# A change to a kernel

A Trainium2 kernel in Tile. Each change is traced through the code before it is run; then its result is given, and at the end why.

## The inputs

From the reference program:

~~~python
D_MODEL = 2048
BATCH = 1
SEQ = 256
DEPTH = 1
MIX_WIDTH = D_MODEL
GDN_HEADS = 8
GDN_HEAD_DIM = 128
GDN_WIDTH = GDN_HEADS * GDN_HEAD_DIM
GDN_CONV = 4
GDN_CHUNK = 64
MOBA_HEADS = 8
MOBA_HEAD_DIM = (MIX_WIDTH - GDN_WIDTH) // MOBA_HEADS
MOBA_WIDTH = MOBA_HEADS * MOBA_HEAD_DIM
MOBA_BLOCK = 256
MOBA_TOPK = 3
MOBA_Q_CHUNK = 32
ROPE_DIM = MOBA_HEAD_DIM // 4
ROPE_THETA = 500000.0
D_FF = 256 * ((8 * D_MODEL // 3 + 255) // 256)
N_MOD = 9
NORM_EPS = 1e-6
IN_COLS = 4 * GDN_WIDTH + 2 * GDN_HEADS + 3 * MOBA_WIDTH
kernel_name = "hymba_gdn_moba_macaron_adaln_block"
_drawn_inputs = setup_inputs
def setup_inputs(seed: int = 0) -> dict:
    key = jax.random.key(seed)
    ks = jax.random.split(key, 24)
    f32 = jnp.float32
    def dense(k, fan_in, shape, gain=1.0):
        return jax.random.normal(k, shape, f32) * (gain * fan_in ** -0.5)
    def gain_vec(k, n):
        return 1.0 + 0.1 * jax.random.normal(k, (DEPTH, n), f32)
    x = jax.random.normal(ks[0], (BATCH, SEQ, D_MODEL), f32)
    c = jax.random.normal(ks[1], (BATCH, D_MODEL), f32)
    w_ada = dense(ks[2], D_MODEL, (DEPTH, D_MODEL, N_MOD * D_MODEL), 0.5)
    b_ada = 0.02 * jax.random.normal(ks[3], (DEPTH, N_MOD * D_MODEL), f32)
    ffn1_pre_g = gain_vec(ks[4], D_MODEL)
    ffn1_post_g = gain_vec(ks[5], D_MODEL)
    ffn1_w_gate = dense(ks[6], D_MODEL, (DEPTH, D_MODEL, D_FF))
    ffn1_w_up = dense(ks[7], D_MODEL, (DEPTH, D_MODEL, D_FF))
    ffn1_w_down = dense(ks[8], D_FF, (DEPTH, D_FF, D_MODEL))
    mix_pre_g = gain_vec(ks[9], D_MODEL)
    mix_post_g = gain_vec(ks[10], D_MODEL)
    w_in = dense(ks[11], D_MODEL, (DEPTH, D_MODEL, IN_COLS))
    gdn_conv_w = dense(ks[12], GDN_CONV, (DEPTH, GDN_CONV, 3 * GDN_WIDTH))
    gdn_a_log = jnp.log(jax.random.uniform(ks[13], (DEPTH, GDN_HEADS), f32, 1.0, 16.0))
    dt = jnp.exp(jax.random.uniform(ks[14], (DEPTH, GDN_HEADS), f32, math.log(1e-3), math.log(1e-1)))
    gdn_dt_bias = dt + jnp.log(-jnp.expm1(-dt))
    gdn_norm_g = gain_vec(ks[15], GDN_HEAD_DIM)
    w_out = dense(ks[16], MIX_WIDTH, (DEPTH, MIX_WIDTH, D_MODEL))
    ffn2_pre_g = gain_vec(ks[17], D_MODEL)
    ffn2_post_g = gain_vec(ks[18], D_MODEL)
    ffn2_w_gate = dense(ks[19], D_MODEL, (DEPTH, D_MODEL, D_FF))
    ffn2_w_up = dense(ks[20], D_MODEL, (DEPTH, D_MODEL, D_FF))
    ffn2_w_down = dense(ks[21], D_FF, (DEPTH, D_FF, D_MODEL))
    return {"x": x, "c": c, "w_ada": w_ada, "b_ada": b_ada,
            "ffn1_pre_g": ffn1_pre_g, "ffn1_post_g": ffn1_post_g,
            "ffn1_w_gate": ffn1_w_gate, "ffn1_w_up": ffn1_w_up, "ffn1_w_down": ffn1_w_down,
            "mix_pre_g": mix_pre_g, "mix_post_g": mix_post_g, "w_in": w_in,
            "gdn_conv_w": gdn_conv_w, "gdn_a_log": gdn_a_log, "gdn_dt_bias": gdn_dt_bias,
            "gdn_norm_g": gdn_norm_g, "w_out": w_out,
            "ffn2_pre_g": ffn2_pre_g, "ffn2_post_g": ffn2_post_g,
            "ffn2_w_gate": ffn2_w_gate, "ffn2_w_up": ffn2_w_up, "ffn2_w_down": ffn2_w_down}
def setup_inputs(seed=0):
    import zlib
    import numpy as np
    out = dict(_drawn_inputs(seed))
    spreads = {}
    factors = {'ffn1_post_g': 3.39, 'ffn2_pre_g': 2.877, 'ffn2_post_g': 3.993}
    for name, (base, spread) in spreads.items():
        noise = np.random.default_rng([zlib.crc32(name.encode()), seed]).standard_normal(out[name].shape)
        drawn = base * np.exp(spread * noise) if base else spread * noise
        out[name] = jnp.asarray(drawn.astype(out[name].dtype))
    for name, factor in factors.items():
        out[name] = (out[name] * factor).astype(out[name].dtype)
    return out
~~~

## The kernel

This version passes the check below. Parts that the changes do not touch are left out, as marked.

~~~python
from contextlib import ExitStack, nullcontext
import numpy as np
import concourse.bass as bass
import concourse.bacc as bacc
import concourse.tile as tile
from concourse import bass_utils, mybir
# ... lines 7 to 12 stand in the diff
PSUM = bass.MemoryType.PSUM
P = 128
SEQ = 256
NT = SEQ // P
D = 2048
KC = D // P
NF = 5632 // 512
PARTS = (range(0, 4), range(4, 8), range(8, NF))
W2 = 2 * P
EPS = 1e-6
SCALE = 128.0 ** -0.5
NEG = -1e30
MAGIC1 = float(0x5F3759DF)
MAGIC = float(0x5F3759DF - (3 << 23) - (1 << 31))
LEAD = 14
STEPS = ((0, 2), (2, 5), (5, 8), (8, 12), (12, 16))
FIRST = 2
DRAIN, EARLY = 2, 1
FILL1, FILL2, FILL3 = 0.52, 0.78, 0.2
RB, WB = 4, 4
# ... lines 33 to 39 stand in the diff
C_Z, C_AB, C_MQ, C_MK, C_MV = 3072, 4096, 4112, 5136, 6160
def constants():
    i = np.arange(P)
    f = np.float32
    c = {}
    c["ident"] = np.eye(P)
    c["ones"] = np.ones((P, P))
    c["tri"] = (i[:, None] <= i[None, :])
    c["emask"] = np.where(i[:, None] <= i[None, :], 0.0, NEG)
    c["m1"] = ((i[None, :] % 2 == 1) & (i[:, None] == i[None, :] - 1))
    for s in LEVELS:
        c[f"m{s}"] = ((i[:, None] // s) % 2 == 1) & (i[None, :] // s == i[:, None] // s - 1)
    sm = np.where(i[None, :] <= i[:, None], 0.0, NEG)
    c["smask"] = np.concatenate([sm, np.zeros((P, P)), sm], axis=1)
    inv = 500000.0 ** (-np.arange(0, 32, 2, dtype=np.float32) / np.float32(32))
# ... lines 55 to 67 stand in the diff
        self.nc, self.tc, self.dr = nc, tc, dr
        self.jobs, self.credit = [], 0.0
        self.queues = ([], [], [])
        self.done = {}
    def step(self):
        for q in self.queues:
            while q:
                if next(q[0], True):
                    q.pop(0)
# ... lines 77 to 81 left out
    def split(self, src, hi, lo):
        self.nc.scalar.copy(hi, src)
        self.nc.vector.tensor_tensor(lo, src, hi.bitcast(F32), op=ALU.subtract)
    def wtile(self, src):
        rows, cols = src.shape
        n, h = rows // P, 1024 // cols
        out = []
        for k in range(0, n, h):
            m = min(h, n - k)
            t = self.rawp.tile([P, h, cols], F32, name="raw", tag="raw")[:, :m]
            self.nc.sync.dma_start(t, src[k * P:(k + m) * P].rearrange("(c p) n -> p c n", p=P))
            hi = self.wp.tile([P, h, cols], F32R, name="whi", tag="whi")[:, :m]
            lo = self.wp.tile([P, h, cols], F32R, name="wlo", tag="wlo")[:, :m]
            self.split(t, hi, lo)
            out.append((hi, lo))
# ... lines 97 to 103 left out
    def unit(self, acc, rows, src, col, stat, pair=False):
        rows = list(rows)
        groups = [[r] for r in rows[:-2]] + ([rows[-2:]] if pair else [[r] for r in rows[-2:]])
        for g in groups:
            ws = [self.wtile(src[r * 512:(r + 1) * 512, col:col + 512]) for r in g]
            for t in range(NT):
                s = slice(t * P, (t + 1) * P)
                for r, w in zip(g, ws):
                    for c in range(4):
                        hi, lo = stat(r * 4 + c)
                        self.mm = self.prod(acc[t], (hi[:, s], lo[:, s]), w(c), r == rows[0] and c == 0,
                                            r == rows[-1] and c == 3)
                self.step()
    def bank(self, kind, shape):
        b = self.banks[kind]
        b.append(b.pop(0))
        return self.psum.tile(shape, F32, name=kind, tag=b[-1], bufs=4 if b[-1] == "acc" else 2)
    def new_acc(self, tag=None):
        if tag:
            self.banks["acc"] = [tag] * 2
        return [self.bank("acc", [P, 512]) for _ in range(NT)]
    def h_at(self, k):
        return self.hT[k // 4][0][:, k % 4], self.hT[k // 4][1][:, k % 4]
    def fill(self):
        if self.jobs:
            self.credit += self.rate
            while self.credit >= 1 and self.jobs:
                self.credit -= 1
                self.jobs.pop(0)()
    def after(self, eng):
        done = self.done.pop(eng, None)
        return self.tc.issue_after(done.ins) if done else nullcontext()
# ... lines 136 to 224 stand in the diff
            for c in range(4):
                nc.tensor.matmul(ps[:, c], self.k("ones"), dg[:, c], start=True, stop=True)
            nc.scalar.copy(G, ps.rearrange("p c n -> p (c n)"))
# ... lines 228 to 233 stand in the diff
        v.tensor_scalar(out.bitcast(I32), t.bitcast(I32), 1, None, op0=ALU.logical_shift_right)
        v.tensor_scalar(out.bitcast(I32), out.bitcast(I32), -1.0, MAGIC, op0=ALU.mult, op1=ALU.add)
        for a2 in (64.0, 16.0, 4.0):
            v.scalar_tensor_tensor(u, out, a2, out, op0=ALU.mult, op1=ALU.mult)
            v.tensor_tensor(u, u, t, op=ALU.mult)
            last = v.scalar_tensor_tensor(out, u, 3.0, out, op0=ALU.subtract, op1=ALU.mult)
        return last
    def rsqrt1(self, out, t, tag):
        v = self.nc.vector
        u, tq = (self.sm.tile([P, 1], F32, name="rq_" + n, tag=tag + n) for n in "uq")
        v.tensor_scalar(out.bitcast(I32), t.bitcast(I32), 1, None, op0=ALU.logical_shift_right)
        v.tensor_scalar(out.bitcast(I32), out.bitcast(I32), -1.0, MAGIC1, op0=ALU.mult, op1=ALU.add)
        v.tensor_scalar(tq, t, -2.0 ** -13, None, op0=ALU.mult)
        for sc, c in ((t, 3.0), (t, 12.0), (tq, -3.0 / 32)):
            v.scalar_tensor_tensor(u, out, sc, out, op0=ALU.mult, op1=ALU.mult)
            last = v.scalar_tensor_tensor(out, u, c, out, op0=ALU.subtract, op1=ALU.mult)
        return last
    def rstd(self, parts, n, tag):
        s, r = (self.sm.tile([P, NT], F32, name=tag + m, tag=tag + m) for m in "sr")
        self.nc.vector.tensor_reduce(s, parts, axis=AX.X, op=ALU.add)
        self.nc.vector.tensor_scalar(s, s, 1.0 / n, EPS, op0=ALU.mult, op1=ALU.add)
# ... lines 255 to 260 left out
    def diag(self, dg, t, s, eng=None):
        if eng:
            return eng.activation(dg[:, t], self.k("ident"), AF.Copy, scale=s[:, t:t + 1])
        return self.nc.vector.tensor_scalar(dg[:, t], self.k("ident"), s[:, t:t + 1], None, op0=ALU.mult)
    def warm(self):
        h = self.hT[3][0]
        with self.tc.issue_after(self.mm.ins):
            ps = self.bank("ms", [P, 512])
            for n in range(WARM):
                self.nc.tensor.matmul(ps, h[:, 0, :P], h[:, 0:2], start=True, stop=True)
    def make_h(self, i, terms, ks, ts=range(NT)):
        nc = self.nc
        s = slice(ts[0] * P, (ts[-1] + 1) * P)
        for j in range(ks[0] // 2, ks[-1] // 2 + 1):
            kk = [k for k in ks if k // 2 == j]
            m = len(kk)
            full = self.tmp.tile([P, 2, SEQ], F32, name="hfull", **self.junk)
            ps = self.bank("ms", [P, 2, SEQ])
            for e, k in enumerate(kk):
                for t in ts:
                    out = ps[:, e, t * P:(t + 1) * P]
                    if len(terms[0]) == 1:
                        nc.tensor.transpose(out, terms[0][0](t, k), self.k("ident"))
                        continue
                    for n, (src, dg) in enumerate(terms):
                        nc.tensor.matmul(out, src(t, k), dg[:, t], start=n == 0, stop=n == len(terms) - 1)
            for e, k in enumerate(kk):
                act = nc.scalar.activation(full[:, e, s], ps[:, e, s], AF.Identity, bias=self.sh[i][:, k:k + 1],
                                           scale=self.d[i][:, k:k + 1])
            hi, lo = (a[:, kk[0] % 4:kk[0] % 4 + m, s] for a in self.hT[kk[0] // 4])
            nc.vector.tensor_copy(hi, full[:, :m, s])
            last = nc.vector.tensor_tensor(lo, full[:, :m, s], hi.bitcast(F32), op=ALU.subtract)
        return act, last
    def square_sum(self, src, acc):
        junk = self.tmp.tile([P, 512], F32, name="junk", **self.junk)
        self.nc.scalar.activation(junk, src, AF.Square, accum_out=acc)
    def stats(self):
        return self.sm.tile([P, 4, NT, 4], F32, name="stats", tag="stats")
# ... lines 299 to 303 left out
    def y_block(self, n, t, y, src, st, G, nxt):
# ... lines 305 to 309 left out
        v.tensor_tensor(y, src, G, op=ALU.mult)
        if nxt:
            junk = self.tmp.tile([P, 512], F32, name="junk", **self.junk)
            v.scalar_tensor_tensor(junk, y, 2.0, self.x[:, t, n * 512:(n + 1) * 512], op0=ALU.mult, op1=ALU.mult,
                                   accum_out=st[:, 1, t, n:n + 1])
            self.square_sum(y, st[:, 2, t, n:n + 1])
    def finish(self, i, ys, st, first=None):
# ... lines 317 to 321 left out
        def add(n, t):
            return v.scalar_tensor_tensor(x(n, t), ys[n][:, t], r[:, t:t + 1], x(n, t), op0=ALU.mult, op1=ALU.add)
        if first is None:
            r = self.sm.tile([P, NT], F32, name="ry", tag="ry")
            for t in range(NT):
# ... lines 327 to 331 left out
                for n in range(4):
                    if n == 3:
                        nc.gpsimd.tensor_tensor(ys[n][:, t], ys[n][:, t], self.G3, op=ALU.mult)
                    if t == 0 and n > 1:
                        u = self.tmp.tile([P, 512], F32, name="ry", tag="t4", bufs=2)
                        nc.scalar.activation(u, ys[n][:, t], AF.Copy, scale=rt)
                        nc.gpsimd.tensor_tensor(x(n, t), x(n, t), u, op=ALU.add)
                    else:
                        with self.tc.issue_after(self.tail.ins) if n == 1 and t == 0 else nullcontext():
                            add(n, t)
                    nc.sync.dma_start(self.dr["out"][t * P:(t + 1) * P, n * 512:(n + 1) * 512], x(n, t))
            return
        r, r2, rr = (self.sm.tile([P, NT], F32, name=m, tag=m) for m in ("fr", "fr2", "frr"))
        dg = self.tmp.tile([P, 2, NT, P], F32, name="dg", **self.junk)
        for t in range(NT):
            su, b = (self.sm.tile([P, 4], F32, name=m, tag=m) for m in ("su", "sb"))
            a = self.sm.tile([P, 1], F32, name="fa", tag="fa")
            rt = r[:, t:t + 1]
            v.tensor_reduce(su, st[:, :, t], axis=AX.X, op=ALU.add)
            v.tensor_scalar(a, su[:, 0:1], 1.0 / D, EPS, op0=ALU.mult, op1=ALU.add)
            self.rsqrt1(rt, a, "fu")
            v.tensor_scalar(b[:, 1:3], su[:, 1:3], 1.0 / D, None, op0=ALU.mult)
            v.tensor_scalar(b[:, 3:4], su[:, 3:4], 1.0 / D, EPS, op0=ALU.mult, op1=ALU.add)
            v.scalar_tensor_tensor(a, b[:, 2:3], rt, b[:, 1:2], op0=ALU.mult, op1=ALU.add)
            v.scalar_tensor_tensor(a, a, rt, b[:, 3:4], op0=ALU.mult, op1=ALU.add)
            v.tensor_scalar(a, a, EPS, None, op0=ALU.max)
            self.rsqrt1(r2[:, t:t + 1], a, "fu")
            done = v.tensor_tensor(rr[:, t:t + 1], rt, r2[:, t:t + 1], op=ALU.mult)
            self.diag(dg[:, 0], t, r2)
            act = self.diag(dg[:, 1], t, rr, nc.scalar)
        cut = lambda f: lambda t, k: f(t, k)[:, k % 4 * P:(k % 4 + 1) * P]
        xk = cut(lambda t, k: x(k // 4, t)), dg[:, 0]
        yk = cut(lambda t, k: ys[k // 4][:, t]), dg[:, 1]
# ... lines 365 to 368 left out
        src, col = first
        acc = self.new_acc("acc")
        ends, mms, w = {-1: (act, done)}, [], {}
        def held(*after):
            st = ExitStack()
            for i in after:
                st.enter_context(self.tc.issue_after(i.ins))
            return st
        def chunk(k, ts):
            n = k // 4
            if n and k % 4 == 0:
                with held(ends[k - 5][1]):
                    for t in range(NT):
                        add(n, t)
                        xs[t] = self.tmp.tile([P, 512], F32, name="xs", **self.gtag)
                        nc.scalar.activation(xs[t], x(n, t), AF.Copy, scale=r2[:, t:t + 1])
            with held(*mms[-1:]):
                ends[k] = self.make_h(i + 1, (xsk,) if n else (xk, yk), (k,), ts)
        def weights(p):
            with held(*ends[p * 2 - 1] if 0 < p < 4 else ()):
                w[p] = self.wtile(src[p * W2:(p + 1) * W2, col:col + 512])
        def products(k, ts):
            hi, lo = self.h_at(k)
            for t in ts:
                s = slice(t * P, (t + 1) * P)
                mm = self.prod(acc[t], (hi[:, s], lo[:, s]), w[k // 2](k % 2), k == 0, k == KC - 1)
            mms.append(mm)
        todo = [(k, (t,)) for t in range(NT) for k in range(APART)] + [(k, range(NT)) for k in range(APART, KC)]
        for m in range(len(todo) + 2):
            if m < len(todo):
                k, ts = todo[m]
                chunk(k, ts)
                if k % 2 == 0 and k // 2 not in w:
# ... lines 402 to 408 stand in the diff
        return acc
    def ffn(self, i, wg, wu, wd, start=None, first=None):
        nc = self.nc
        units = [(m, n) for n in range(NF) for m in "gu"]
        src = {"g": wg, "u": wu}
        gT = {}
        def product(u, acc, place=None):
            m, n = u
            if m == "g":
                gT[n] = sl = place or self.tmp.tile([P, NT, 512], F32, name="silu", tag="t4", bufs=2)
                for t in range(NT):
                    nc.scalar.activation(sl[:, t], acc[t], AF.Silu)
# ... lines 421 to 424 left out
        def turn(n):
            sl, pss = gT[n], []
            for j in range(2):
                ps = self.bank("ms", [P, 2, SEQ])
                for e in range(2):
                    for t in range(NT):
                        c = j * 2 + e
                        nc.tensor.transpose(ps[:, e, t * P:(t + 1) * P], sl[:, t, c * P:(c + 1) * P], self.k("ident"))
                pss.append(ps)
            hi = self.gp.tile([P, 4, SEQ], F32R, name="ghi", tag="ghi")
            lo = self.gp.tile([P, 4, SEQ], F32R, name="glo", tag="glo")
            for j, ps in enumerate(pss):
                jj = slice(j * 2, j * 2 + 2)
# ... lines 438 to 440 left out
        st = self.stats()
        lead = self.lead(units[:LEAD], src, start, product, turn) if start else ()
        for nth, blocks in enumerate(PARTS):
            for n in blocks:
# ... lines 445 to 448 left out
                for m in "gu":
                    acc, first = first or self.new_acc(), None
                    if (m, n) != units[0]:
                        self.unit(acc, range(4), src[m], n * 512, self.h_at)
# ... lines 453 to 457 left out
            if last and i < 2:
                self.queues[0].append(self.x_squares(st))
            for n in range(4):
                acc = self.new_acc()
                if last:
                    G = self.gate_rows(i, n)
                self.unit(acc, range(len(blocks)), wd[base * 512:], n * 512, stat, last and n == 3)
                if nth == 0:
                    ys[n] = self.tmp.tile([P, NT, 512], F32, name=f"y{n}", tag=f"y{n}")
                for t in range(NT):
# ... lines 468 to 471 left out
                    to = y if not last or i == n - 1 == 2 else self.tmp.tile([P, 512], F32, name="ysum", **self.junk)
                    self.tail = nc.vector.tensor_tensor(to, y, acc[t], op=ALU.add)
# ... lines 474 to 476 left out
    def lead(self, units, src, start, product, turn):
# ... lines 478 to 484 left out
        for nth, (k0, k1) in enumerate(STEPS):
# ... lines 486 to 491 left out
            for m, u in enumerate(units):
# ... lines 493 to 497 left out
                w = self.wtile(src[u[0]][k0 * P:k1 * P, u[1] * 512:(u[1] + 1) * 512])
                acc = kept.get(u) or self.new_acc("mix")
                first = u in part or k0 == 0
                for t in range(NT):
                    s = slice(t * P, (t + 1) * P)
                    for k in range(k0, k1):
                        hi, lo = self.h_at(k)
                        self.prod(acc[t], (hi[:, s], lo[:, s]), w(k - k0), first and k == k0,
                                  k == (k1 if u in part else KC) - 1)
                    if u in part:
                        pt = part[u][:, t]
                        if k0 == 0:
                            nc.scalar.copy(pt, acc[t])
                        else:
                            nc.vector.tensor_tensor(pt, pt, acc[t], op=ALU.add)
                if k1 == KC:
# ... lines 514 to 519 left out
    def tok_unit(self, col):
        acc = self.new_acc()
        self.unit(acc, range(4), self.dr["w_in"], col, self.h_at)
        return acc
    def conv_unit(self, which, half):
        nc = self.nc
        pre = self.tmp.tile([P, 4, SEQ], F32, name="qkv"[which] + "T", tag="b4", bufs=NB4)
        for c in range(4):
            col = which * 1024 + half * 512 + c * P
            w = self.wtile(self.dr["w_in"][:, col:col + P])
            ps = self.bank("acc", [P, SEQ])
            for k in range(KC):
                self.prod(ps, w(k), self.h_at(k), k == 0, k == KC - 1)
                if k % 8 == 7:
                    self.step()
            o = (which * 8 + half * 4 + c) * 4
            cw = lambda j: self.conv[:, o + j:o + j + 1]
            nc.scalar.activation(pre[:, c], ps, AF.Copy, scale=cw(3))
            for j in range(1, 4):
                nc.vector.scalar_tensor_tensor(pre[:, c, j:], ps[:, :SEQ - j], cw(3 - j), pre[:, c, j:],
                                               op0=ALU.mult, op1=ALU.add)
        nc.scalar.activation(pre, pre, AF.Silu)
        return pre
    def norm_sums(self, t, ss):
        nc = self.nc
        sq = self.tmp.tile([P, 4, SEQ], F32, name="sq", tag="b4", bufs=NB4)
        nc.scalar.activation(sq, t, AF.Square)
        for _ in range(LAG_SUMS):
            yield
        ps = self.bank("ms", [P, NT, 4])
        for u in range(NT):
            for c in range(4):
                nc.tensor.matmul(ps[:, u, c:c + 1], sq[:, c, u * P:(u + 1) * P], self.k("ones")[:, 0:1],
                                 start=True, stop=True)
        nc.vector.tensor_scalar(ss, ps, EPS, None, op0=ALU.add)
        yield
    def gates(self):
        nc = self.nc
        v = nc.vector
        one = lambda shp, n: self.yp.tile(shp, F32, name=n)
        S = [P, NT, 8]
# ... lines 561 to 567 stand in the diff
        yield
        ps = self.bank("ms", [P, SEQ])
        for k in range(KC):
            nc.tensor.matmul(ps[0:32], ab[:, k], self.h_at(k)[0], start=k == 0, stop=False, skip_group_check=True)
        for k in range(KC):
            nc.tensor.matmul(ps[0:16], ab[:, k, 0:16], self.h_at(k)[1], start=False, stop=k == KC - 1,
                             skip_group_check=True)
        r = self.tmp.tile([P, SEQ], F32, name="abT", tag="b2", bufs=NB2)[0:32]
        nc.scalar.copy(r, ps[0:32])
        yield
        ps = self.bank("ms", [P, NT, 32])
        for u in range(NT):
            nc.tensor.transpose(ps[:, u], r[:, u * P:(u + 1) * P], self.k("ident")[0:32, 0:32])
        ab2 = one([P, NT, 32], "ab2")
        nc.scalar.copy(ab2, ps)
        v.tensor_tensor(ab2[:, :, 0:16], ab2[:, :, 0:16], ab2[:, :, 16:32], op=ALU.add)
        ps = ab2
        yield
        v.tensor_tensor(t, ps[:, :, 0:8], adt[:, None, 8:16].to_broadcast(S), op=ALU.add)
        nc.scalar.activation(self.beta, ps[:, :, 8:16], AF.Exp, scale=-1.0)
        v.tensor_scalar(self.beta, self.beta, 1.0, None, op0=ALU.add)
# ... lines 589 to 591 left out
        last = nc.scalar.activation(e, e, AF.Exp, scale=-1.0)
        v.tensor_scalar(p, e, 2.0, None, op0=ALU.add)
# ... lines 594 to 597 left out
        for n in (13, 11, 9, 7, 5, 3):
            v.scalar_tensor_tensor(p, p, 1.0 / n, g, op0=ALU.add, op1=ALU.mult)
        v.scalar_tensor_tensor(e, p, 1.0, e, op0=ALU.add, op1=ALU.mult)
        v.tensor_scalar(t, t, 0.0, None, op0=ALU.max)
        v.scalar_tensor_tensor(t, e, 2.0, t, op0=ALU.mult, op1=ALU.add)
        with self.tc.issue_after(last.ins):
            nc.scalar.activation(adt[:, 0:8], adt[:, 0:8], AF.Exp)
        v.scalar_tensor_tensor(g, t, -1.0, adt[:, None, 0:8].to_broadcast(S), op0=ALU.mult, op1=ALU.mult)
        for _ in range(LAG_G):
            yield
        ps = self.bank("ms", S)
        for u in range(NT):
            nc.tensor.matmul(ps[:, u], self.k("tri"), g[:, u], start=True, stop=True)
        v.tensor_copy(G, ps)
        eG = one([P, 8], "eG")
        nc.scalar.activation(eG, G[:, 1], AF.Exp)
        self.g, self.G_, self.eG = g, G, eG
        yield
    def z_unit(self, half, z, acc=None):
        nc = self.nc
        acc = acc or self.tok_unit(C_Z + half * 512)
        for t in range(NT):
            nc.scalar.activation(z[:, t].rearrange("p h d -> p (h d)"), acc[t], AF.Silu)
            nc.vector.tensor_tensor(z[:, t], z[:, t], self.ng[:, None, :].to_broadcast([P, 4, P]), op=ALU.mult)
    def gdn(self, half, qT, kT, vT, ssq, ssk, o):
# ... lines 623 to 625 left out
        hs = slice(half * 4, half * 4 + 4)
        B4 = [P, 4, P]
        sm = lambda n, shp=(P, NT, 4): self.sm.tile(list(shp), F32, name=n, tag=n)
        b2 = lambda n: self.tmp.tile(B4, F32, name=n, tag="b2", bufs=NB2)
        ms = lambda: self.bank("ms", B4)
        bc = lambda a: a[:, :, None].to_broadcast(B4)
        ident = self.k("ident")
# ... lines 633 to 643 left out
        at = lambda t: lambda p: t[:, p]
        E, L, T, M, X = ([b2(n) for _ in range(NT)] for n in ("E", "L", "T", "M", "X"))
        for u in range(NT):
            gr = each(lambda p: self.g[:, u, half * 4 + p:half * 4 + p + 1].to_broadcast([P, P]),
# ... lines 648 to 650 left out
                v.scalar_tensor_tensor(E[u][:, p], gr[:, p], self.G_[:, u, h:h + 1], self.k("emask"),
                                       op0=ALU.subtract, op1=ALU.min)
# ... lines 653 to 671 left out
            v.tensor_tensor(T[u], T[u], self.kb("ident"), op=ALU.add)
# ... lines 673 to 695 left out
        ps = each(at(E[0]), at(w0))
# ... lines 697 to 738 left out
                nc.tensor.transpose(ps[:, p], o[:, u, p], self.k("ident"))
# ... lines 740 to 742 left out
    def rope_unit(self, col, name):
        nc = self.nc
        v = nc.vector
        acc = self.tok_unit(col)
        r = self.tmp.tile([P, NT, 4, P], F32, name=name + "r", tag="b4", bufs=NB4)
        for t in range(NT):
# ... lines 749 to 758 left out
            v.tensor_tensor(r[:, t, :, 16:32], u[:, 2], u[:, 3], op=ALU.add)
        return r
    def moba(self, half, raw, V):
# ... lines 762 to 764 left out
        hi, lo = self.yT[2 + half]
        part = (slice(0, P), slice(P, 3 * P))
        ident = self.k("ident")
        ms = lambda n: self.bank("ms", [P, n])
        b2 = lambda n: self.tmp.tile([P, 3 * P], F32, name=n, tag="b2", bufs=NB2)
        qk = []
        for r in raw:
            t = self.tmp.tile([P, 4, SEQ], F32, name="mt", tag="b4", bufs=NB4)
            for j in range(2):
                ps = self.bank("ms", [P, 2, SEQ])
                for e in range(2):
                    for u in range(NT):
                        nc.tensor.transpose(ps[:, e, u * P:(u + 1) * P], r[:, u, j * 2 + e], ident)
                nc.scalar.copy(t[:, j * 2:j * 2 + 2], ps)
            qk.append(t)
            yield
        kT, qT = qk
        st = [{} for _ in range(4)]
        def scores(p):
            ps = ms(3 * P)
# ... lines 785 to 787 left out
            v.tensor_tensor(s, ps, self.k("smask"), op=ALU.add)
            nb = st[p]["nb"] = self.sm.tile([P, 2], F32, name="nb", tag="nb")
            for t in range(NT):
                v.tensor_reduce(nb[:, t:t + 1], s[:, part[t]], axis=AX.X, op=ALU.max)
            v.tensor_scalar(nb, nb, -SCALE, None, op0=ALU.mult)
        def soft(p):
            s, nb = st[p]["s"], st[p]["nb"]
            den = self.sm.tile([P, 2], F32, name="den", tag="den")
            for t in range(NT):
                nc.scalar.activation(s[:, part[t]], s[:, part[t]], AF.Exp, bias=nb[:, t:t + 1], scale=SCALE,
                                     accum_out=den[:, t:t + 1])
# ... lines 799 to 801 left out
        def turn(p):
            s = st[p]["s"]
            ps = ms(3 * P)
            for b in range(3):
                nc.tensor.transpose(ps[:, b * P:(b + 1) * P], s[:, b * P:(b + 1) * P], ident)
            pt = st[p]["pt"] = b2("PT")
            nc.scalar.copy(pt, ps)
        def values(p):
            pt = st[p]["pt"]
            ps = ms(SEQ)
            mm(ps[:, 0:P], V[:, 0, p], pt[:, 0:P], start=True, stop=True)
            mm(ps[:, P:], V[:, 0, p], pt[:, P:2 * P], start=True, stop=False)
            mm(ps[:, P:], V[:, 1, p], pt[:, 2 * P:], start=False, stop=True)
            self.split(ps, hi[:, p], lo[:, p])
        stages = (scores, soft, turn, values)
        for n in range(4 + len(stages) - 1):
            for i, f in reversed(list(enumerate(stages))):
                if 0 <= n - i < 4:
                    f(n - i)
# ... lines 821 to 828 stand in the diff
        nc.gpsimd.dma_start(self.conv, self.dr["conv"])
        self.ng = self.yp.tile([P, P], F32, name="ng")
        nc.gpsimd.dma_start(self.ng, self.dr["ng"].broadcast_to([P, P]))
        t4 = lambda n: self.tmp.tile([P, NT, 4, P], F32, name=n, tag="b4", bufs=NB4)
        z0 = t4("z0")
        self.queues[0].append(self.gates())
        self.z_unit(0, z0, acc)
        qa, qb = self.queues[:2]
        for half in range(2):
            ssk, ssq = (self.sm.tile([P, NT, 4], F32, name="ss", tag="ss", bufs=4) for _ in range(2))
            kT = self.conv_unit(1, half)
            qb.append(self.norm_sums(kT, ssk))
            qT = self.conv_unit(0, half)
            qb.append(self.norm_sums(qT, ssq))
            vT = self.conv_unit(2, half)
            o = t4("o")
            qa.append(self.gdn(half, qT, kT, vT, ssq, ssk, o))
            if half == 0:
                qa.append(self.gdn_gate(0, o, z0))
        for half in range(2):
            kr = self.rope_unit(C_MK + half * 512, "k")
            qr = self.rope_unit(C_MQ + half * 512, "q")
            acc = self.tok_unit(C_MV + half * 512)
            V = t4("V")
            for t in range(NT):
                nc.scalar.copy(V[:, t].rearrange("p h d -> p (h d)"), acc[t])
            qb.append(self.moba(half, (kr, qr), V))
        z1 = t4("z1")
        self.z_unit(1, z1)
        qa.append(self.gdn_gate(1, o, z1))
        ys = []
        st = self.stats()
        qb.append(self.x_squares(st))
        stat = lambda k: (self.yT[k // 4][0][:, k % 4], self.yT[k // 4][1][:, k % 4])
        for n in range(4):
            acc = self.new_acc()
            G = self.gate_rows(1, n)
            self.unit(acc, (0, 2, 3, 1), self.dr["w_out"], n * 512, stat, n == 3)
            y = self.tmp.tile([P, NT, 512], F32, name=f"y{n}", tag="b4", bufs=NB4)
            ys.append(y)
            for t in range(NT):
                self.y_block(n, t, y[:, t], acc[t], st, G, True)
        return ys, st
    def pools(self, st, names):
        for n, (bufs, space) in names.items():
            kw = {"space": space} if space else {}
            setattr(self, n, st.enter_context(self.tc.tile_pool(name=n, bufs=bufs, reuse_waits="tile", **kw)))
    def run(self, stages=3):
        nc, tc, dr = self.nc, self.tc, self.dr
        with ExitStack() as st:
# ... lines 879 to 925 stand in the diff
                def h(k0, k1):
                    xs = self.tmp.tile([P, NT, 512], F32, name="xs", tag="t4", bufs=2)
                    for t in range(NT):
                        nc.scalar.activation(xs[:, t, :(k1 - k0) * P], self.x[:, t, k0 * P:k1 * P], AF.Copy,
                                             scale=r[:, t:t + 1])
                    self.make_h(0, ((lambda t, k: xs[:, t, (k - k0) * P:(k - k0 + 1) * P],),), range(k0, k1))
                start.h = h
                ys, st = self.ffn(0, dr["w1g"], dr["w1u"], dr["w1d"], start)
                acc = self.finish(0, ys, st, (dr["w_in"], C_Z) if stages > 1 else None)
                if stages == 1:
                    return
            with ExitStack() as s2:
                self.banks = {"acc": ["acc"], "ms": ["ms", "ms", "mix", "mix"]}
                self.pools(s2, {"yp": (1, None), "adap": (2, None), "tmp": (1, None)})
                self.junk = self.gtag = {"tag": "b2", "bufs": NB2}
                self.plan((5, 7, 6), FILL2)
                ys, st = self.mixer(acc)
                acc = self.finish(1, ys, st, (dr["w2g"], 0) if stages > 2 else None)
                if stages == 2:
# ... lines 945 to 963 stand in the diff
    a = np.ascontiguousarray
# ... lines 965 to 985 stand in the diff
    r = bass_utils.run_bass_kernel_spmd(nc, [ins], core_ids=[0])
    return r.results[0]["out"].reshape(1, SEQ, D)
~~~

## The check

Each version is built for the chip and then run in the instruction-level simulator with its race detector on. The run must end, and the outputs must be finite and agree with the reference within bounds. A version can fail by a data race, a semaphore race, a deadlock, NaN or inf, wrong values, a read of memory that it has not written, or a refusal by the build. The simulator fills memory that was never written with NaN and refuses most reads of bytes that still belong to an earlier tile. Tile gives a tile its slot at its first write; tiles of one tag take their slots in the order in which the code first writes them, while other ready work may be reordered; a deadlock over slots is found when the kernel is built.

## Change 1, to the kernel above

~~~diff
--- before.py
+++ after.py
@@ -7,6 +7,7 @@
 F32 = mybir.dt.float32
 F32R = mybir.dt.float32r
 I32 = mybir.dt.int32
+BF16 = mybir.dt.bfloat16
 AF = mybir.ActivationFunctionType
 ALU = mybir.AluOpType
 AX = mybir.AxisListType
@@ -33,7 +34,7 @@
 NB4, NB2 = 7, 12
 WARM = 18
 APART = 2
-OFF = 48
+OFF = 16
 LAG_G, LAG_ROWS, LAG_SUMS = 6, 2, 4
 BANKS6 = ["acc"] * 4 + ["mix"] * 2
 LEVELS = (2, 4, 8, 16, 32, 64)
@@ -55,13 +56,14 @@
     ang = np.arange(SEQ, dtype=np.float32)[:, None] * inv.astype(np.float32)[None, :]
     for n, v in (("cos", np.cos(ang)), ("sin", np.sin(ang))):
         c[n] = v.reshape(NT, P, 16).transpose(1, 0, 2).reshape(P, NT * 16)
-    off, cols, n = {}, [], 0
+    off, cols = {}, ([], [])
     for k, v in c.items():
-        off[k] = (n, v.shape[1])
-        n += v.shape[1]
-        cols.append(v.astype(f))
-    return np.ascontiguousarray(np.concatenate(cols, axis=1)), off
-CONST, COFF = constants()
+        m = k[0] == "m" or k in ("emask", "smask")
+        off[k] = (m, sum(w.shape[1] for w in cols[m]), v.shape[1])
+        cols[m].append(v.astype(f))
+    full, masks = (np.ascontiguousarray(np.concatenate(w, axis=1)) for w in cols)
+    return full, masks.astype(mybir.dt.np(BF16)), off
+CONST, MASKS, COFF = constants()
 NC = CONST.shape[1]
 class Layer:
     def __init__(self, nc, tc, dr):
@@ -136,89 +138,48 @@
     def drain(self):
         while self.jobs:
             self.jobs.pop(0)()
-    def ada_step(self, acc, srcs, k):
-        rows, cols = srcs[0].shape
-        n = rows // P
-        w = self.adap.tile([P, n, len(srcs), cols], F32, name="ada", tag="ada")
-        for v, src in enumerate(srcs):
-            self.nc.sync.dma_start(w[:, :, v], src.rearrange("(c p) n -> p c n", p=P))
-        for c in range(n):
-            s = self.sc[:, k + c:k + c + 1]
-            if k + c == 0:
-                with self.after("act"):
-                    self.nc.scalar.activation(acc, w[:, c], AF.Copy, scale=s)
-            else:
-                with self.after("dve"):
-                    self.nc.vector.scalar_tensor_tensor(acc, w[:, c], s, acc, op0=ALU.mult, op1=ALU.add)
-    def ada_jobs(self, v, done):
+    def ada_piece(self, acc, v, k, h):
+        w = self.adap.tile([P, D // 2], F32, name="ada", tag="ada")
+        r, cols = (v * KC + k) * P, slice(h * D // 2, (h + 1) * D // 2)
+        self.nc.sync.dma_start(w, self.dr["w_adaT"][r:r + P, cols])
+        with self.after("dve"):
+            self.nc.vector.scalar_tensor_tensor(w, w, 1.0, self.scb[:, cols], op0=ALU.mult, op1=ALU.mult,
+                                                accum_out=acc[:, h, k:k + 1])
+    def ada_jobs(self, v, ks, fin):
         st = {}
-        def job(half, k):
+        def job(k, h):
             def go():
-                if k == 0:
-                    st["acc"] = self.adap.tile([P, 1, 1024], F32, name="acc", tag="acc", bufs=1)
-                o = v * D + half * 1024
-                self.ada_step(st["acc"], [self.dr["w_ada"][k * P:(k + 1) * P, o:o + 1024]], k)
-                if k == KC - 1:
-                    done(range(half * 8, half * 8 + 8), st["acc"][:, 0])
+                if (k, h) == (ks[0], 0):
+                    st["acc"] = self.sm.tile([P, 2, KC], F32, name="am", tag="am", bufs=1)
+                self.ada_piece(st["acc"], v, k, h)
+                if (k, h) == (ks[-1], 1):
+                    fin(v, slice(ks[0], ks[-1] + 1), st["acc"])
             return go
-        return [job(h, k) for h in range(2) for k in range(KC)]
-    def col_sums(self, ps, acc, n):
-        for j in range(n):
-            self.nc.tensor.matmul(ps[:, j:j + 1], acc[:, j * P:(j + 1) * P], self.k("ones")[:, 0:1],
-                                  start=True, stop=True)
+        return [job(k, h) for k in ks for h in range(2)]
     def k(self, name):
-        o, n = COFF[name]
+        m, o, n = COFF[name]
+        if m:
+            return self.masks[:, o:o + n]
         return self.cst[:, o:o + n] if o < W2 else self.mcst[:, o - W2:o - W2 + n]
-    def fin_shift(self, i, js, acc):
-        n = len(js)
-        ps = self.bank("ms", [P, 512])
-        self.col_sums(ps, acc, n)
-        b0 = 3 * i * KC + js[0]
-        self.nc.vector.tensor_tensor(self.sh[i][:, js[0]:js[0] + n], ps[:, :n],
-                                     self.bgt[:, b0:b0 + n], op=ALU.add)
-    def fin_scale(self, i, js, acc):
-        n = len(js)
-        ps = self.bank("ms", [P, 512])
-        self.col_sums(ps, acc, n)
-        b0 = (3 * i + 1) * KC + js[0]
-        g0 = 9 * KC + i * KC + js[0]
-        d = self.d[i][:, js[0]:js[0] + n]
-        self.nc.vector.tensor_tensor(d, ps[:, :n], self.bgt[:, b0:b0 + n], op=ALU.add)
-        self.nc.vector.tensor_scalar(d, d, 1.0, None, op0=ALU.add)
-        self.nc.vector.tensor_tensor(d, d, self.bgt[:, g0:g0 + n], op=ALU.mult)
-    def fin_gate(self, i, js, acc):
-        n = len(js)
-        ps = self.bank("ms", [P, 512])
-        self.col_sums(ps, acc, n)
-        b0 = (3 * i + 2) * KC + js[0]
-        g0 = 12 * KC + js[0]
-        d = self.gc[:, js[0]:js[0] + n]
-        self.nc.vector.tensor_tensor(d, ps[:, :n], self.bgt[:, b0:b0 + n], op=ALU.add)
-        self.nc.vector.tensor_tensor(d, d, self.bgt[:, g0:g0 + n], op=ALU.mult)
-    def fin_gate_rows(self, i, js, acc):
-        v = self.nc.vector
-        g = self.wide[1].tile([P, 1024], F32, name="gate", **self.wide[0])
-        self.gate[js[0] // 8] = g
-        for n in range(2):
-            c = slice(n * 512, n * 512 + 512)
-            o = js[0] * P + n * 512
-            b, pg = (self.tmp.tile([P, 512], F32, name="G", **self.gtag) for _ in range(2))
-            for t, r in ((b, 2 * i), (pg, 2 * i + 1)):
-                self.nc.sync.dma_start(t, self.dr["gr"][r:r + 1, o:o + 512].broadcast_to([P, 512]))
-            ps = self.bank("ms", [P, 512])
-            self.nc.tensor.matmul(ps, self.k("ones"), acc[:, c], start=True, stop=True)
-            v.tensor_tensor(g[:, c], ps, b, op=ALU.add)
-            v.scalar_tensor_tensor(g[:, c], g[:, c], 0.5, pg, op0=ALU.mult, op1=ALU.mult)
+    def fin(self, v, ks, acc):
+        i, m = v // 3, v % 3
+        out = (self.sh, self.d, self.gc)[m][i][:, ks]
+        at = lambda n: self.bgt[:, n * KC + ks.start:n * KC + ks.stop]
+        w = self.nc.vector
+        w.tensor_tensor(out, acc[:, 0, ks], acc[:, 1, ks], op=ALU.add)
+        w.tensor_tensor(out, out, at(v), op=ALU.add)
+        if m == 1:
+            w.scalar_tensor_tensor(out, out, 1.0, at(9 + i), op0=ALU.add, op1=ALU.mult)
+        if m == 2:
+            w.scalar_tensor_tensor(out, out, 1.0 if i == 1 else 0.5, at(12 + i), op0=ALU.mult, op1=ALU.mult)
     def gate_rows(self, i, n):
-        if i != 1:
-            return self.gate[n // 2][:, n % 2 * 512:n % 2 * 512 + 512]
         nc = self.nc
         G = self.tmp.tile([P, 512], F32, name="G", **self.gtag)
         def stages():
             dg = self.tmp.tile([P, 4, P], F32, name="dg", **self.junk)
             for c in range(4):
                 k = n * 4 + c
-                nc.vector.tensor_scalar(dg[:, c], self.k("ident"), self.gc[:, k:k + 1], None, op0=ALU.mult)
+                nc.vector.tensor_scalar(dg[:, c], self.k("ident"), self.gc[i][:, k:k + 1], None, op0=ALU.mult)
             for _ in range(LAG_ROWS):
                 yield
             ps = self.bank("ms", [P, 4, P])
@@ -228,6 +189,18 @@
             yield
         self.queues[2].append(stages())
         return G
+    def spread_c(self):
+        nc = self.nc
+        one = self.tmp.tile([1, P], F32, name="one", **self.junk)
+        nc.vector.memset(one, 1.0)
+        for h in range(2):
+            row = self.tmp.tile([1, D // 2], F32, name="row", tag="t4", bufs=2)
+            nc.sync.dma_start(row, self.dr["c"][:, h * D // 2:(h + 1) * D // 2])
+            for n in range(2):
+                ps = self.bank("acc", [P, 512])
+                nc.tensor.matmul(ps, one, row[:, n * 512:(n + 1) * 512], start=True, stop=True)
+                o = h * D // 2 + n * 512
+                nc.scalar.activation(self.scb[:, o:o + 512], ps, AF.Silu)
     def rsqrt(self, out, t, tag):
         v = self.nc.vector
         u = self.sm.tile(list(t.shape), F32, name="rq_u", tag=tag)
@@ -402,7 +375,7 @@
                     weights(k // 2)
             if m > 1:
                 products(*todo[m - 2])
-        self.done["act"], dve = ends[KC - 1]
+        dve = ends[KC - 1][1]
         with self.tc.issue_after(dve.ins):
             for t in range(NT):
                 self.done["dve"] = add(0, t)
@@ -561,7 +534,7 @@
         self.beta, g, G, t, e, p = (one(S, n) for n in ("beta", "g", "G", "gt", "ge", "gp_"))
         w = self.tmp.tile([P, KC, 16], F32, name="wab", tag="b2", bufs=NB2)
         nc.gpsimd.dma_start(w, self.dr["w_ab"].rearrange("p (k n) -> p k n", n=16))
-        adt = one([P, 16], "adt")
+        adt = self.adt
         nc.gpsimd.dma_start(adt, self.dr["adt"].broadcast_to([P, 16]))
         ab = self.tmp.tile([P, KC, 32], F32R, name="ab", tag="b2", bufs=NB2)
         self.split(w, ab[:, :, 0:16], ab[:, :, 16:32])
@@ -821,8 +794,10 @@
             yield
     def mixer(self, acc):
         nc = self.nc
-        self.yp.tile([P, OFF], F32, name="off")
+        self.adt = self.yp.tile([P, 16], F32, name="adt")
         self.yT = [[self.yp.tile([P, 4, SEQ], F32R, name=f"yt{p}{g}") for p in "hl"] for g in range(4)]
+        self.masks = self.yp.tile([P, MASKS.shape[1]], BF16, name="masks")
+        nc.gpsimd.dma_start(self.masks, self.dr["masks"])
         self.mcst = self.yp.tile([P, NC - W2], F32, name="mcst")
         nc.gpsimd.dma_start(self.mcst, self.dr["const"][:, W2:])
         self.conv = self.yp.tile([P, 96], F32, name="convw")
@@ -879,47 +854,31 @@
             self.pools(st, {"cp": (1, None), "rawp": (RB, None), "wp": (WB, None),
                             "hp": (1, None), "sm": (2, None), "psum": (1, PSUM)})
             self.banks = {"acc": BANKS6[:], "ms": ["ms"]}
-            self.sc = self.cp.tile([P, KC], F32, name="sc")
-            nc.sync.dma_start(self.sc, dr["cT"])
-            self.bgt = self.cp.tile([P, 13 * KC], F32, name="bgt")
+            self.bgt = self.cp.tile([P, 15 * KC], F32, name="bgt")
             self.cst = self.cp.tile([P, W2], F32, name="cst")
             self.x = self.cp.tile([P, NT, D], F32, name="x")
-            nc.scalar.activation(self.sc, self.sc, AF.Silu)
-            self.d = [self.cp.tile([P, KC], F32, name=f"d{i}") for i in range(3)]
-            self.gc = self.cp.tile([P, KC], F32, name="gc")
-            self.gate = [None] * 2
-            self.sh = [self.cp.tile([P, KC], F32, name=f"sh{i}") for i in range(3)]
+            self.scb = self.cp.tile([P, D], F32, name="scb")
+            self.sh, self.d, self.gc = ([self.cp.tile([P, KC], F32, name=f"{n}{i}") for i in range(3)]
+                                        for n in ("sh", "d", "gc"))
             with ExitStack() as s1:
-                self.pools(s1, {"gp": (4, None), "adap": (3, None), "tmp": (1, None)})
+                self.pools(s1, {"gp": (4, None), "adap": (4, None), "tmp": (1, None)})
                 self.gp.tile([P, OFF], F32, name="off", bufs=1)
                 self.junk = {"tag": "junk", "bufs": 3}
                 self.gtag = {"tag": "G", "bufs": 2}
-                self.wide = {"tag": "acc5", "bufs": 2}, self.adap
                 def start(k0, k1):
-                    n = (k1 - k0) * P
-                    m = max(1, 512 // n)
-                    fin = self.fin_shift, self.fin_scale
-                    acc = self.adap.tile([P, 2, 512], F32, name="acc5", tag="acc5", bufs=2)[:, :, :n]
-                    def job(r):
-                        def go():
-                            self.ada_step(acc, [dr["w_ada"][r * P:(r + m) * P, v * D + k0 * P:v * D + k1 * P]
-                                                for v in range(2)], r)
-                            if r + m == KC:
-                                for v in (1, 0):
-                                    fin[v](0, range(k0, k1), acc[:, v])
-                        return go
-                    self.jobs = [job(r) for r in range(0, KC, m)]
+                    self.jobs = [f for v in (1, 0) for f in self.ada_jobs(v, range(k0, k1), self.fin)]
+                self.spread_c()
                 start(*STEPS[0])
                 xs = self.sm.tile([P, NT, 4], F32, name="xs", tag="xs")
                 for n in range(FIRST):
                     self.jobs.pop(0)()
+                nc.sync.dma_start(self.cst, dr["const"][:, :W2])
+                nc.sync.dma_start(self.bgt, dr["bg"])
                 for t in range(NT):
                     nc.sync.dma_start(self.x[:, t], dr["x"][t * P:(t + 1) * P])
                     for n in range(4):
                         self.square_sum(self.x[:, t, n * 512:(n + 1) * 512], xs[:, t, n:n + 1])
                     self.jobs.pop(0)()
-                nc.sync.dma_start(self.cst, dr["const"][:, :W2])
-                nc.sync.dma_start(self.bgt, dr["bg"])
                 self.drain()
                 r = self.rstd(xs, D, "rx")
                 self.new_h()
@@ -945,19 +904,17 @@
                     return
             with ExitStack() as s3:
                 self.banks = {"acc": BANKS6[:], "ms": ["ms"]}
-                self.pools(s3, {"gp": (4, None), "adap": (3, None), "tmp": (1, None)})
+                self.pools(s3, {"gp": (4, None), "adap": (4, None), "tmp": (1, None)})
                 self.gp.tile([P, OFF], F32, name="off", bufs=1)
                 self.junk = {"tag": "junk", "bufs": 3}
                 self.gtag = {"tag": "G", "bufs": 2}
-                self.wide = {"tag": "wide", "bufs": 2}, self.tmp
                 self.plan((8,), FILL3)
                 ys, st = self.ffn(2, dr["w2g"], dr["w2u"], dr["w2d"], first=acc)
                 self.finish(2, ys, st)
     def plan(self, vs, rate):
         self.jobs, self.rate, self.credit = [], rate, 0.0
         for v in vs:
-            f = (self.fin_shift, self.fin_scale, self.fin_gate if v == 5 else self.fin_gate_rows)[v % 3]
-            self.jobs += self.ada_jobs(v, lambda js, a, f=f, i=v // 3: f(i, js, a))
+            self.jobs += self.ada_jobs(v, range(KC), self.fin)
 def kernel(x, c, w_ada, b_ada, ffn1_pre_g, ffn1_post_g, ffn1_w_gate, ffn1_w_up, ffn1_w_down,
            mix_pre_g, mix_post_g, w_in, gdn_conv_w, gdn_a_log, gdn_dt_bias, gdn_norm_g, w_out,
            ffn2_pre_g, ffn2_post_g, ffn2_w_gate, ffn2_w_up, ffn2_w_down, stages=3):
@@ -965,21 +922,20 @@
     n = np.asarray
     cols = lambda v: n(v).reshape(-1, P).T
     ins = {
-        "x": a(n(x)[0]), "cT": a(cols(c)), "w_ada": a(n(w_ada)[0]),
+        "x": a(n(x)[0]), "c": a(n(c)), "w_adaT": a(n(w_ada)[0].T),
         "bg": a(np.concatenate([cols(b_ada), cols(ffn1_pre_g), cols(mix_pre_g), cols(ffn2_pre_g),
-                                cols(mix_post_g)], axis=1)),
-        "gr": a(np.stack([r for i, g in enumerate((ffn1_post_g, mix_post_g, ffn2_post_g))
-                          for r in (n(b_ada)[0, (3 * i + 2) * D:(3 * i + 3) * D], n(g)[0])])),
+                                cols(ffn1_post_g), cols(mix_post_g), cols(ffn2_post_g)], axis=1)),
         "w1g": a(n(ffn1_w_gate)[0]), "w1u": a(n(ffn1_w_up)[0]), "w1d": a(n(ffn1_w_down)[0]),
         "w2g": a(n(ffn2_w_gate)[0]), "w2u": a(n(ffn2_w_up)[0]), "w2d": a(n(ffn2_w_down)[0]),
         "w_in": a(n(w_in)[0]), "w_out": a(n(w_out)[0]),
         "w_ab": a(n(w_in)[0][:, C_AB:C_MQ].reshape(KC, P, 16).transpose(1, 0, 2).reshape(P, KC * 16)),
         "conv": a(n(gdn_conv_w)[0].reshape(4, 24, P).transpose(2, 1, 0).reshape(P, 96)),
         "adt": a(np.concatenate([n(gdn_a_log), n(gdn_dt_bias)], axis=1)),
-        "ng": a(n(gdn_norm_g)), "const": CONST,
+        "ng": a(n(gdn_norm_g)), "const": CONST, "masks": MASKS,
     }
     nc = bacc.Bacc("TRN2", target_bir_lowering=False, num_devices=1)
-    dr = {k: nc.dram_tensor(k, v.shape, F32, kind="ExternalInput").ap() for k, v in ins.items()}
+    dr = {k: nc.dram_tensor(k, v.shape, BF16 if k == "masks" else F32, kind="ExternalInput").ap()
+          for k, v in ins.items()}
     dr["out"] = nc.dram_tensor("out", (SEQ, D), F32, kind="ExternalOutput").ap()
     with tile.TileContext(nc) as tc:
         Layer(nc, tc, dr).run(stages)
~~~

### Trace

1. The diff, hunk by hunk.
- `BF16` added; `OFF` 48 to 16 (pad tile in `gp`).
- `constants()`: masks split into bf16 `MASKS`; `COFF` entries become (mask flag, offset, width).
- `ada_step`/`fin_*` replaced by `ada_piece`, `ada_jobs`, `fin`: tile tag `ada` [P,1024], accumulator tag `am` [P,2,16] with `bufs=1`, `scb`, `bgt`.
- `gate_rows`: every stage uses the queued diag path, `gc[i]`, tags `G`, `junk`, bank `ms`.
- `spread_c`: tags `junk`, `t4`, bank `acc`, writes `scb`.
- `finish`: `done["act"]` dropped.
- `gates`/`mixer`: `adt` moved, `masks` tile and its DMA.
- `run`: `sc` removed, `scb` [P,2048], `bgt` 15 blocks, `adap` bufs 4, `cst`/`bgt` loads earlier, `wide` removed.
- `plan` and host inputs: `c`, `w_adaT`, longer `bg`, `masks`.

2. Constants. The flag is set for `m1`, `m2`..`m64`, `emask`, `smask`. The full table holds ident (0), ones (128), tri (256), cos (384), sin (416); NC = 448, `mcst` has 192 columns. `o < W2` sends ident and ones to `cst`, tri to `mcst[:, 0:128]`. Mask values 0 and 1 are exact in bf16, and -1e30 stays a finite large negative. The mask DMA is bf16 to bf16, so no cast. The printed readers are vector ops: `op1=ALU.min` with `emask`, `tensor_tensor(s, ps, self.k("smask"))` with one PSUM input. The Trainium skill (VectorE: DVE Perf Modes) gives fp32 internal compute, so a bf16 stream is converted. The users of `m*` and `kb` are in left-out lines.

3. `spread_c`. `one` [1,128] is memset, `row` [1,1024] is loaded twice into the two `t4` slots. Each matmul has K=1, M=128, N=512, `start=True, stop=True`, one bank. Offsets o = 0, 512, 1024, 1536 cover all of `scb`, and every partition holds silu(c). It is called before the first job pops, so `scb` has its writer first.

4. `ada_piece`. Row r = (v·16+k)·128: v=0,k=0 gives 0; v=8,k=15 gives 143·128 = 18304, ending at 18432 = 9·2048, the row count of `w_adaT`. `h * D // 2` gives 0:1024 and 1024:2048. Partition p accumulates output column v·D+k·128+p, which matches `cols()` layout (column v·16+k, partition p). `w` is fully written by the DMA before the in-place product; both SBUF inputs start at partition 0. `accum_out` on this instruction is used the same way in `y_block`, into one fresh element per call.

5. `fin`. For ks = range(0,2): jobs (0,0),(0,1),(1,0),(1,1) write `acc[:, h, 0:2]`, then `fin` reads `acc[:, 0, 0:2]` and `acc[:, 1, 0:2]`; only written columns are read. `at(v)` is the bias block, `at(9+i)` the pre gains, `at(12+i)` the post gains, in the host's order; 15·16 = 240 columns. The gate factor is 0.5 for i = 0, 2 and 1.0 for i = 1, as in the two removed functions. Slot `am`: v=1's tile is last read in `fin`, then v=0's tile is first written later on the same vector stream; one slot suffices.

6. Is `bgt` loaded before the first `fin`? The first step has 8 jobs (v=1 four, v=0 four). Two pop under `FIRST`, then the `bgt` DMA, then job 3 at t=0 and job 4 (with `fin`) at t=1. The moved `dma_start(self.bgt, ...)` precedes it. `drain()` runs the other four before `h`.

7. Job counts. `plan` still gives 32 jobs a vector (16·2, before 2·16), so the rates are unchanged. `fin` now runs once after job 32 instead of after 16 and 32, so `gc[i]` is written only at the end. Before, for i = 0 and 2, `self.gate[0]` and `self.gate[1]` were needed from n=0 and n=2. Whether all 32 jobs are traced before `gate_rows(i, 0)` is decided in left-out lines. With `done["act"]` gone, only an issue-order edge is lost; `after("act")` had its one caller removed.

8. `gate_rows` in the ffn. Before, i ≠ 1 returned a finished tile. Now `G` is written by a generator in `queues[2]`. `step()` advances each queue once: `next` returns None at a yield; the loop exit is in left-out lines. Trips: step 1 writes `dg`, step 2 passes the second yield, step 3 traces the matmuls and `nc.scalar.copy(G, ...)`. The last part has blocks range(8,11), three rows: without pair three groups × NT = 6 steps, with pair (n=3) two groups, 4 steps. `G` is therefore written inside `unit`, before its reader after `unit`.

9. Slots of `G` (bufs 2). G0 and G1 take the two slots; G2 is first written in unit 2, after G0's `y_block` multiply from n=0. For i=2, n=3, `self.G3` lives into `finish` and holds one slot with nothing allocated after it. The removed `b`, `pg` tiles of the tag no longer compete.

10. Slots of `junk` (bufs 3), with `x_squares` in queue 0. `dg` is written at step 1 and read at step 3 by matmuls that besides it need only `ones` and an `ms` bank. `square_sum` junk tiles have no reader and release on their own scalar write. Could a `ysum` tile block `dg`? `ysum` of n−1 is read by ops traced before unit n, which depend on G(n−1), already made. No waiter holds a slot that its own producer needs. The `ms` bank (bufs 2) is freed by the scalar copy right after the four matmuls; [P,4,128] fp32 is 2 KiB, each matmul starting and stopping its own group.

11. SBUF per partition, as deltas. `cp`: +8192 (`scb`) +128 (`bgt`) +128 (`gc`) −64 (`sc`) = +8384; `sm` +128. Stage 1: `adap` was 3×4096 + 4096 (`acc`) + 2×4096 (`acc5`) = 24576, now 4×4096 = 16384; `gp` −128; `t4` keeps 4096 a slot. Net +192. Stage 2: `adap` 12288 to 8192; constants were 1472 columns × 4 = 5888 bytes outside `cst`, now masks 1408×2 = 2816 plus 768. That count disagrees: masks are emask 128 + m1 128 + six levels 768 + smask 384 = 1408 columns, plus 192 gives 1600 columns, 6400 bytes before. Saving 2816, pad 192 gone. Net 8512 − 4096 − 2816 − 192 = +1408. Stage 3: `adap` 16384 unchanged, `wide` −8192, net +192. The absolute total cannot be formed from printed lines.

12. `adt`: allocated in `mixer` before `gates()` first runs, written by the broadcast DMA in `gates` before its reads.

13. Weighing. No fault follows from the printed lines. The open points rank: stage 2 growing by 1408 bytes against an unknown margin, then `gc[i]` completing later than the old half-gates, then bf16 masks in unseen readers. The riskiest new access is the read of `G` in the ffn, closed by `self.step()` running at least four times in `unit` against three needed. The forecast is a pass.

Verdict before the run: it passes the check (chance of passing: 66 in 100).

### Result

The version passed the check.

## Why change 1 passed

A near version read memory that it had not written, or went out of bounds:

~~~text
RuntimeError: Attempt to read data for sbuf tensor bgt_73 (id: 6) accessed memory that's uninitialized
~~~

From that version to this one:

~~~diff
--- before.py
+++ after.py
@@ -35,5 +35,5 @@
 WARM = 18
 APART = 2
-OFF = 48
+OFF = 16
 LAG_G, LAG_ROWS, LAG_SUMS = 6, 2, 4
 BANKS6 = ["acc"] * 4 + ["mix"] * 2
@@ -795,6 +795,4 @@
     def mixer(self, acc):
         nc = self.nc
-        self.conv = self.yp.tile([P, 96], F32, name="convw")
-        nc.gpsimd.dma_start(self.conv, self.dr["conv"])
         self.adt = self.yp.tile([P, 16], F32, name="adt")
         self.yT = [[self.yp.tile([P, 4, SEQ], F32R, name=f"yt{p}{g}") for p in "hl"] for g in range(4)]
@@ -803,4 +801,6 @@
         self.mcst = self.yp.tile([P, NC - W2], F32, name="mcst")
         nc.gpsimd.dma_start(self.mcst, self.dr["const"][:, W2:])
+        self.conv = self.yp.tile([P, 96], F32, name="convw")
+        nc.gpsimd.dma_start(self.conv, self.dr["conv"])
         self.ng = self.yp.tile([P, P], F32, name="ng")
         nc.gpsimd.dma_start(self.ng, self.dr["ng"].broadcast_to([P, P]))
@@ -862,5 +862,5 @@
                                         for n in ("sh", "d", "gc"))
             with ExitStack() as s1:
-                self.pools(s1, {"gp": (4, None), "adap": (3, None), "tmp": (1, None)})
+                self.pools(s1, {"gp": (4, None), "adap": (4, None), "tmp": (1, None)})
                 self.gp.tile([P, OFF], F32, name="off", bufs=1)
                 self.junk = {"tag": "junk", "bufs": 3}
@@ -873,4 +873,6 @@
                 for n in range(FIRST):
                     self.jobs.pop(0)()
+                nc.sync.dma_start(self.cst, dr["const"][:, :W2])
+                nc.sync.dma_start(self.bgt, dr["bg"])
                 for t in range(NT):
                     nc.sync.dma_start(self.x[:, t], dr["x"][t * P:(t + 1) * P])
@@ -878,6 +880,4 @@
                         self.square_sum(self.x[:, t, n * 512:(n + 1) * 512], xs[:, t, n:n + 1])
                     self.jobs.pop(0)()
-                nc.sync.dma_start(self.cst, dr["const"][:, :W2])
-                nc.sync.dma_start(self.bgt, dr["bg"])
                 self.drain()
                 r = self.rstd(xs, D, "rx")
@@ -905,5 +905,5 @@
             with ExitStack() as s3:
                 self.banks = {"acc": BANKS6[:], "ms": ["ms"]}
-                self.pools(s3, {"gp": (4, None), "adap": (3, None), "tmp": (1, None)})
+                self.pools(s3, {"gp": (4, None), "adap": (4, None), "tmp": (1, None)})
                 self.gp.tile([P, OFF], F32, name="off", bufs=1)
                 self.junk = {"tag": "junk", "bufs": 3}
~~~

The near version stopped on a read of `bgt` before anything had written it. Of the differing lines, only one pair touches `bgt`: the position of `nc.sync.dma_start(self.bgt, dr["bg"])`.

The first step is `(0, 2)`, so `ada_jobs` gives 2 × 2 = 4 jobs per vector, v=1 first. `FIRST` pops two jobs, and the `for t in range(NT)` loop pops one per trip. The fourth pop, at t=1, is job (k=1, h=1). It calls `fin`, which runs `w.tensor_tensor(out, out, at(v), op=ALU.add)` with `at` slicing `self.bgt`. The message names only the tensor; by the printed order, this instruction is the first reader of `bgt`.

In the near version the load stood after that loop. The rule comes from the code's order and the message: a read traced before its tile's first write has no writer to wait on, and the simulator refuses most such reads, this vector read among them. Here the load is traced right after the `FIRST` pops, so that read depends on the DMA.

The original kernel had the load after the loop too. There n = 256 and m = 2 gave 8 jobs, and `fin[v]` ran only when `r + m == KC`, the eighth job. That job ran inside `self.drain()`, after the load. The change moved the first reader to pop four, so the load had to move with it.

On a chip. No chip run of this version is shown, and a pass in the simulator leaves that open.

The trace in hindsight. Step 6 decided it: the fourth pop carries `fin`, and the moved `bgt` load precedes it. Step 13 ranked the read of `G` as riskiest, while the near run failed at `bgt`.

Step 11 holds one false count, "1472 columns × 4 = 5888 bytes", which the step itself corrects to 1600 columns and 6400 bytes. "12288 to 8192": the old stage-2 `adap` held 2×4096 + 4096 = 12288 and now holds 8192, which stands. "pad 192 gone ... +1408": the old `OFF` pad was 48×4 = 192, also right, and `adt` existed before. Step 2 slips once: it places the users of `kb` in left-out lines, but `self.kb("ident")` is printed in `gdn`. Neither slip changes the verdict.

Steps 2, 7 and 8 rested on left-out lines. For the simulator, the pass settles the stage-2 space, the timing of `gc[i]` and the bf16 mask readers.

To carry over. When a change alters how many jobs a queue holds or which job carries the finishing step, count the pops up to the first finishing job. Check that the load of every tile it reads is traced before that pop.
